# A change to a kernel

A Trainium2 kernel in Tile. Each change is traced through the code before it is run; then its result is given, and at the end why.

## The inputs

From the reference program:

~~~python
D_MODEL = 1024
BATCH = 1
SEQ = 1024
DEPTH = 1
CTX_LEN = 256
GRID_W = 64
CHUNK = 64
EPS = 1e-6
GLA_HEADS = 4
GLA_DK = 64
GLA_DV = 128
GLA_INNER = GLA_HEADS * GLA_DV
GLA_RANK = 16
GLA_GATE_NORM = 16.0
SSD_HEADS = 8
SSD_P = 64
SSD_N = 64
SSD_GROUPS = 2
SSD_INNER = SSD_HEADS * SSD_P
SSD_CONV_DIM = SSD_INNER + 2 * SSD_GROUPS * SSD_N
CONV_K = 3
D_MIX = GLA_INNER + SSD_INNER
D_FF = -(-8 * D_MODEL // (3 * 256)) * 256
PROJ_SIZES = (GLA_HEADS * GLA_DK, GLA_HEADS * GLA_DK, GLA_INNER, GLA_INNER, 2 * GLA_RANK,
              SSD_INNER, SSD_CONV_DIM, 2 * SSD_HEADS)
D_IN_PROJ = sum(PROJ_SIZES)
PROJ_SPLITS = tuple(int(s) for s in np.cumsum(PROJ_SIZES)[:-1])
DEPTH_2 = 2
N_META = 16
POOL_WIDTH = D_MODEL // 2
POOL_WINDOWS = (2, 4, 8, 16)
POOL_GROUPS = len(POOL_WINDOWS)
POOL_GROUP_DIM = POOL_WIDTH // POOL_GROUPS
N_HEADS = 8
QK_NOPE_DIM = 64
QK_ROPE_DIM = 32
QK_HEAD_DIM = QK_NOPE_DIM + QK_ROPE_DIM
V_HEAD_DIM = 64
MLA_WIDTH = N_HEADS * V_HEAD_DIM
def setup_inputs(seed=0):
    out = dict(first_inputs(seed))
    for name, value in second_inputs(seed + 1).items():
        if name != "x":
            out[name + "_2"] = value
    return out
def setup_inputs(seed=0):
    import zlib
    import numpy as np
    out = dict(_drawn_inputs(seed))
    spreads = {}
    factors = {'ctx': 2.94,
     'c_ctx': 4.583,
     'conv_b': 5.998,
     'gla_bg_f': 3.611,
     'gla_bg_b': 3.731,
     'meta_tokens_2': 6.7,
     'norm_gain_2': 8.0,
     'pool_scale_2': 8.0,
     'q_a_norm_gain_2': 8.0,
     'kv_a_norm_gain_2': 8.0,
     'w_q_b_2': 3.538,
     'q_norm_gain_2': 8.0,
     'k_norm_gain_2': 8.0}
    for name, (base, spread) in spreads.items():
        noise = np.random.default_rng([zlib.crc32(name.encode()), seed]).standard_normal(out[name].shape)
        drawn = base * np.exp(spread * noise) if base else spread * noise
        out[name] = __import__('jax').numpy.asarray(drawn.astype(out[name].dtype))
    for name, factor in factors.items():
        out[name] = (out[name] * factor).astype(out[name].dtype)
    return out
~~~

## The kernel

This version passes the check below. Parts that the changes do not touch are left out, as marked.

~~~python
from contextlib import ExitStack, contextmanager
from itertools import chain, cycle, islice
import numpy as np
import concourse.bass as bass
import concourse.tile as tile
from concourse import mybir
F32 = mybir.dt.float32
F32R = mybir.dt.float32r
I32 = mybir.dt.int32
BF16 = mybir.dt.bfloat16
U8 = mybir.dt.uint8
AF = mybir.ActivationFunctionType
ALU = mybir.AluOpType
AX = mybir.AxisListType
PSUM = bass.MemoryType.PSUM
DRAM = bass.MemoryType.DRAM
D = 1024
T = 1024
TC = 256
TA = T + TC
NT = T // 128
# ... lines 22 to 26 left out
L2 = T + NM
# ... lines 28 to 30 left out
WINS = tuple((NM + 128 * i, 128) for i in range(NT))
B_U, B_ZP, B_CQ, B_CKV, B_KR, B_ZM, B_GP, B_GM = 0, 512, 1024, 1792, 2048, 2080, 2592, 3616
# ... lines 33 to 35 left out
def _constants():
    j = np.arange(128)[:, None]
    i = np.arange(128)[None, :]
    lv = []
    for b in (32, 16, 8, 4, 2):
        h = b // 2
        lv.append(((j // b) == (i // b)) & ((j % b < h) != (i % b < h)))
    lv.append(j == i)
    lv = [m[:, :64] | m[:, 64:] for m in lv]
# ... lines 45 to 57 left out
    for dr in range(2):
        eq, km = [], []
        for b in GLA_B:
            hb = b // 2
            first = lambda a: a % b < hb
            same = t // b == u // b
            own = same & (first(t) == first(u))
            half = lambda m, s: m[:, ~first(u[0]) if s else first(u[0])]
            eq.append(half(own & ((t >= u) if dr else (t <= u)), 1 - dr))
            km.append(half(own & ((t < u) if dr else (t > u)), dr))
        gm.append(np.concatenate(eq[:4] + km[:4] + eq[4:] + km[4:6] + ([t >= u, t < u] if dr else [t <= u, t > u]), axis=1))
    return {
        "k_gm": np.stack(gm, axis=1).astype(np.float32),
        "k_ident": np.eye(128, dtype=np.float32),
        "k_lvl": np.stack(lv, axis=1).astype(np.float32),
# ... lines 73 to 77 left out
class Builder:
# ... lines 79 to 84 left out
    def sbt(self, shape, dtype=F32, tag=None, bufs=1, name=None, pool=None):
        return (pool or self.sb)(tag or name).tile(list(shape), dtype, tag=tag or name, name=name or tag, bufs=bufs)
# ... lines 87 to 110 left out
        self.sb, self.wp, self.ps, self.pbufs, self.wbufs, self.turn = old
# ... lines 112 to 122 left out
    def pst(self, shape, tag="mm"):
        if tag in self.turn:
            tag = next(self.turn[tag])
        return self.ps[tag].tile(list(shape), F32, tag=tag, name=tag, bufs=self.pbufs[tag])
# ... lines 127 to 130 left out
    def hi(self, out, src, eng="act"):
        nc = self.nc
        if eng == "act":
            nc.scalar.copy(out, src)
# ... lines 135 to 160 left out
    def mm3(self, out, terms, start=True, stop=True):
        nc = self.nc
        n = len(terms)
        for j, (ah, al, bh, bl) in enumerate(terms):
            nc.tensor.matmul(out, ah, bh, start=start and j == 0, stop=False)
            nc.tensor.matmul(out, ah, bl, start=False, stop=False)
            ins = nc.tensor.matmul(out, al, bh, start=False, stop=stop and j == n - 1)
        return ins
# ... lines 169 to 206 left out
    def setup(self):
# ... lines 208 to 211 left out
        rows = lambda a: a.rearrange("(r c) -> r c", c=128)
        self.load(cc[0:8], rows(d["c"][0]))
        self.load(cc[8:16], rows(d["c_ctx"]))
# ... lines 215 to 217 left out
        ps = self.pst([128, 512], tag="ax")
# ... lines 219 to 221 left out
        nc.scalar.mul(self.ct[:, :, 0:2], ps[:, 0:16].rearrange("p (s k) -> p k s", s=2), 0.5)
    def vectors(self):
        nc, d = self.nc, self.d
        rows = lambda a: a.rearrange("(r c) -> r c", c=128)
        v1 = self.sbt([128, 128], name="v1")
        nc.vector.memset(v1, 0.0)
        self.load(v1[0:48], rows(d["b_mod"][0]))
        self.load(v1[48:56], rows(d["norm_mix_pre"][0]))
        self.load(v1[56:62], rows(d["conv_b"][0]))
        self.load(v1[62:64], rows(d["gla_bg_f"][0]))
        self.load(v1[64:66], rows(d["gla_bg_b"][0]))
        self.load(v1[66:120], d["conv_w"][0].rearrange("a b (r c) -> (a b r) c", c=128))
        self.load(v1[120:121], rows(d["gla_norm"][0]))
# ... lines 235 to 239 left out
        ps = self.pst([128, 512], tag="ax")
# ... lines 241 to 249 left out
        vh = self.const([128, 152], 0)
        nc.vector.tensor_scalar(vh, self.vc[:, 0:152], 0.5, None, ALU.mult)
        self.g_glah = vh[:, 120:121]
        self.v2h = vh[:, 128:152]
    def mod01(self):
# ... lines 255 to 257 left out
        bc = lambda a: a.unsqueeze(2).to_broadcast([128, a.shape[1], 2])
        for h in range(2):
# ... lines 260 to 275 left out
            hs = slice(4 * h, 4 * h + 4)
            for g, o in enumerate((self.mS, self.mA)):
                nc.vector.tensor_tensor(o[:, hs], pt[:, :, 32 * g:32 * g + 2], bc(self.bm[:, 8 * g + 4 * h:8 * g + 4 * h + 4]), ALU.add)
            nc.vector.scalar_tensor_tensor(self.mA[:, hs], self.mA[:, hs], 1.0, bc(self.g_pre[:, hs]), ALU.add, ALU.mult)
    def norm_rows(self, src, t0, nt):
# ... lines 281 to 290 left out
        for t, x in enumerate(xs):
# ... lines 292 to 307 left out
    def proj_alloc(self):
        dram = lambda shape, name: self.dr.tile(shape, F32, name=name)
        self.kd = dram([2, 128, TA], "kd")
        self.qd = dram([2, 128, T], "qd")
        self.vd1 = dram([TA // 128, 128, 512], "vd1")
        self.xbc = dram([6, 128, TA], "xbc")
        self.srd = dram([NT, 128, 512], "srd")
        self.szd = dram([4, 128, T], "szd")
        self.gtd = dram([2, TA // 128, 128, 512], "gtd")
        self.og = dram([NT, 128, 512], "ogla")
        self.x1d = dram([NT, 128, D], "x1d")
        self.fad = dram([D_FF // 128, 128, T], "fad")
        self.so = dram([NT, 128, 512], "so")
        self.yd = dram([NT, 128, D], "yd")
# ... lines 322 to 328 left out
    def proj_slices(self, w, hc, hl, evac):
        if hc:
            self.gemm_fm(w, 8, hc, ((0, TC),), lambda ps, c0, n: evac(ps, T, n))
# ... lines 332 to 335 left out
    def proj_lrdt(self, hc, hl):
# ... lines 337 to 345 left out
        for _ in self.proj_slices(self.wsplit(wf, 8, 128), hc, hl, lambda ps, c0, n: nc.scalar.copy(lrdt[:, c0:c0 + n], ps)):
# ... lines 347 to 349 left out
    def proj_copy(self, col, dst, hc, hl, scale=1.0):
        nc = self.nc
        def evac(ps, c0, n):
            o = self.sbt([128, 512], tag="pe", bufs=2, pool=self.pe)
            nc.scalar.mul(o[:, :n], ps, scale)
            self.store(dst[:, c0:c0 + n], o[:, :n])
        yield from self.proj_fm_steps(col, hc, hl, evac)
    def proj_conv(self, i, hc, hl):
        nc = self.nc
        dims = {0: (T // 64, 64), T: (1, TC)}
# ... lines 360 to 364 left out
        def evac(ps, c0, n):
            o = T if c0 >= T else 0
            gw = dims[o][1]
            r0 = (c0 - o) // gw
            nc.scalar.copy(grid[o][:, 1 + r0:1 + r0 + n // gw, 1:1 + gw], ps.rearrange("p (r w) -> p r w", w=gw))
        self.proj_fm(C_X + 128 * i, hc, hl, evac)
        for o, g in grid.items():
# ... lines 372 to 374 left out
            for j, (a, c) in enumerate(taps):
# ... lines 376 to 385 left out
    def proj_tm(self, col, hc, hl, evac):
        for c in range(2):
            w = [self.wload(self.d["w_in"][0, kk * 512:(kk + 1) * 512, col + c * 256:col + (c + 1) * 256], 4, 256) for kk in range(2)]
            for h, t0, nt in ((hl, 0, NT),) + (((hc, NT, TC // 128),) if hc else ()):
# ... lines 390 to 396 left out
    def proj_v(self, hc, hl):
        def evac(ps, t, c):
            o = self.sbt([128, 512], tag="pe", bufs=2, pool=self.pe)
            self.nc.scalar.copy(o[:, :256], ps)
# ... lines 401 to 421 left out
    def front(self, hl):
        d = self.d
        with self.phase("fr", psum=turns(mm="mm pa mm pa", ax="pb pb pc", gt="pd")) as self.fr:
            hc = tuple(self.sbt([128, 8, TC], F32R, name="hc" + x) for x in "hl")
            with self.phase("s1", psum=None):
                self.to_fm_mod(d["ctx"][0], 0, 2, 1, *hc)
                for t0 in range(0, NT, 4):
# ... lines 429 to 444 left out
    def gate_setup(self):
# ... lines 446 to 449 left out
        for i, x in enumerate("fb"):
# ... lines 451 to 455 left out
        nc.gpsimd.memset(self.reset[:, T:T + 1], 0.0)
# ... lines 457 to 461 left out
        for dr, x in enumerate("fb"):
# ... lines 463 to 465 left out
        nc.scalar.activation(self.nea, self.nea, AF.Exp)
        nc.vector.tensor_scalar(self.nea, self.nea, -1.0, None, ALU.mult)
    @staticmethod
    def chunks(a):
        return a[:, 0:T].rearrange("p (c t) -> p c t", t=128)
    def reverse_cum(self, u, c, g):
        nc = self.nc
        nc.vector.tensor_tensor(u, g, c, ALU.subtract)
        uv, tot = self.chunks(u), self.chunks(c)[:, :, 127:128]
        nc.vector.tensor_tensor(uv, uv, tot.to_broadcast(list(uv.shape)), ALU.add)
        nc.vector.tensor_scalar(u[:, T:TA], u[:, T:TA], c[:, TA - 1:TA], None, ALU.add)
    def chunk_rest(self, out, c, dr):
        nc = self.nc
        ov, cv = self.chunks(out), self.chunks(c)
        tot = cv[:, :, 0:1] if dr else cv[:, :, 127:128]
        nc.vector.tensor_tensor(ov, tot.to_broadcast(list(cv.shape)), cv, ALU.subtract)
        tot = c[:, T:T + 1] if dr else c[:, TA - 1:TA]
        nc.vector.tensor_scalar(out[:, T:TA], c[:, T:TA], -1.0, tot, ALU.mult, ALU.add)
    def gla_gates(self, tiles, lrdt):
        nc = self.nc
        xs, es = [], []
        for t0 in tiles:
            x, e = (self.sbt([128, TA], tag=t, bufs=2)[:, 0:1024] for t in ("gx", "ge"))
            for j in range(2):
                ps = self.pst([128, 512], tag="gt")
                nc.tensor.matmul(ps, lrdt[:, (t0 + j) * 128:(t0 + j + 1) * 128], self.wg, start=True, stop=True)
                nc.scalar.copy(x[:, 512 * j:512 * j + 512], ps)
            nc.scalar.activation(e, x, AF.Abs)
            nc.scalar.activation(e, e, AF.Exp, scale=-1.0)
            xs.append(x)
            es.append(e)
            if len(xs) == 2 or t0 == tiles[-1]:
                for z in es:
                    nc.scalar.activation(z, z, AF.Ln, bias=1.0)
                for x, e, t in zip(xs, es, tiles[tiles.index(t0) + 1 - len(xs):]):
                    nc.vector.scalar_tensor_tensor(e, x, 0.0, e, ALU.min, ALU.subtract)
                    h, l = x.bitcast(F32R), e.bitcast(F32R)
                    self.hi(h, e)
                    self.lo(l, e, h)
                    for i, z in enumerate((x, e)):
                        self.store(self.gtd[i, t:t + 2].rearrange("t p c -> p t c"), z.rearrange("p (t c) -> p t c", t=2))
                xs, es = [], []
    def gla_sums(self, out, g, t, dr, c0, n, more=None):
        nc = self.nc
        terms = [(x[:, t, dr], self.gm[:, dr, c0:c0 + n]) for x in g]
        if more is not None:
            terms += [(x[:, more, dr], self.gone) for x in g]
        for i, (a, m) in enumerate(terms):
            nc.tensor.matmul(out, a, m, start=i == 0, stop=i == len(terms) - 1)
    def gla_pair(self, p):
# ... lines 516 to 522 stand in the diff
            nc.scalar.copy(g[i][:, 0, 0, 0:1], self.ones[:, 0:1])
            self.load(g[i].bitcast(F32), self.gtd[i, :, :, p * 256:(p + 1) * 256].rearrange("t p (d c) -> p t d c", d=2))
        self.load(k, self.kd[p])
        self.load(q, self.qd[p])
        self.load(v, self.vd1[:, :, p * 256:(p + 1) * 256].rearrange("t p c -> p t c"))
        kdT = self.sbt([128, TA // 128, 2, 2, 64], tag="kdT")
        qd = [self.sbt([128, T], tag=f"qd{h}") for h in range(2)]
        dec = self.sbt([128, 2, NT], tag="gdec", bufs=2)
        for dr in range(2):
            e2 = self.sbt([128, TA], tag="gE2", bufs=2, pool=self.pg)
            for t0 in range(0, TA // 128, 4):
                m = min(4, TA // 128 - t0)
                ps = self.pst([128, 512], tag="pr")
                for j in range(m):
                    t = t0 + j
                    more = {(0, NT): NT + 1, (1, NT + 1): NT}.get((dr, t))
                    self.gla_sums(ps[:, j * 128:(j + 1) * 128], g, t, dr, GLA_E, 128, more)
                nc.scalar.activation(e2[:, t0 * 128:(t0 + m) * 128], ps[:, :m * 128], AF.Exp, scale=G)
            nc.gpsimd.tensor_tensor(e2, k, e2, ALU.mult)
            for t0 in range(0, TA // 128, 4):
                m = min(4, TA // 128 - t0)
                ps = self.pst([128, 512], tag="pr")
                for j in range(m):
                    nc.tensor.transpose(ps[:, j * 128:(j + 1) * 128], e2[:, (t0 + j) * 128:(t0 + j + 1) * 128], self.ident)
                nc.scalar.copy(kdT[:, t0:t0 + m, :, dr, :], ps[:, :m * 128].rearrange("p (t h k) -> p t h k", h=2, k=64))
        S = self.sbt([128, NT, 2, 128], tag="gS")
        f, bk = slice(0, 64), slice(64, 128)
        lhs = lambda t, h: kdT[:, t, h].rearrange("p d k -> p (d k)")
        vh = lambda t, h: v[:, t, h * 128:(h + 1) * 128]
        ps = self.pst([128, 512], tag="pr")
        for h in range(2):
            for t in range(2):
                nc.tensor.matmul(ps[:, h * 128:(h + 1) * 128], lhs(NT + t, h), vh(NT + t, h), start=t == 0, stop=t == 1)
        pv = ps[:, 0:256].rearrange("p (h v) -> p h v", h=2)
        nc.scalar.copy(S[f, 0], pv[f])
        nc.scalar.copy(S[bk, NT - 1], pv[bk])
        for t0 in range(0, NT, 2):
            ps = self.pst([128, 512], tag="pr")
            for j in range(4):
                ins = nc.tensor.matmul(ps[:, j * 128:(j + 1) * 128], lhs(t0 + j // 2, j % 2), vh(t0 + j // 2, j % 2), start=True, stop=True)
            pv = ps.rearrange("p (t h v) -> p t h v", t=2, h=2)
            n = min(2, NT - 1 - t0)
            nc.scalar.copy(S[f, t0 + 1:t0 + 1 + n], pv[f, 0:n])
            n = min(t0, 1)
            nc.scalar.copy(S[bk, t0 - n:t0 + 1], pv[bk, 1 - n:2])
        yield ins
        att = self.sbt([128, NT, 2, 128], tag="att")
        rows = [slice(64 * h, 64 * h + 64) for h in range(2)]
        HC = NT // 2
        for half in range(2):
            cs = slice(HC * half, HC * half + HC)
            hs = slice(HC * half * 128, HC * (half + 1) * 128)
            E = []
            for c0, n in GLA_P:
                E.append(self.sbt([128, HC, 2, 512], tag="gE", bufs=2, pool=self.pg))
                for j in range(HC):
                    ps = self.pst([128, 2, 512], tag="lv")
                    for dr in range(2):
                        self.gla_sums(ps[:, dr, 0:n], g, HC * half + j, dr, c0, n)
                    nc.scalar.activation(E[-1][:, j, :, 0:n], ps[:, :, 0:n], AF.Exp, scale=G)
            ch = lambda a: a.rearrange("p (c t) -> p c t", t=128)
            for dr in range(2):
                e1 = E[1][:, :, dr, 320:448]
                for h in range(2):
                    r, o = rows[h], rows[dr]
# ... lines 588 to 618 stand in the diff
                elif b == 64:
                    nc.scalar.copy(attd, ps)
# ... lines 621 to 635 stand in the diff
            ss = self.sbt([128, 4, 2], tag="gss", bufs=2)
            ps = self.pst([128, 4, 2, 128], tag="lv")
            for j in range(4):
                c = 4 * half + j
                for h in range(2):
                    nc.tensor.matmul(ps[:, j, h], att[:, c, h], vh(c, h), start=True, stop=False)
                    ins = nc.tensor.matmul(ps[:, j, h], qd[h][:, c * 128:(c + 1) * 128], S[:, c, h], start=False, stop=True)
            jk = self.sbt([128, 128], BF16, tag="gjunk")
            for j in range(4):
                for h in range(2):
                    nc.scalar.activation(jk, ps[:, j, h], AF.Square, accum_out=ss[:, j, h:h + 1])
            rr = self.rsq(ss.rearrange("p c h -> p (c h)"), 8, 1.0 / 128, EPS)
            nc.vector.tensor_tensor(y, ps, rr.rearrange("p (c h) -> p c h", h=2).unsqueeze(3).to_broadcast([128, 4, 2, 128]), ALU.mult)
            self.store(self.og[cs, :, p * 256:(p + 1) * 256].rearrange("c p v -> p c v"), y.rearrange("p c h v -> p c (h v)"))
            yield ins
    def gla(self):
        nc = self.nc
        self.lvl = self.sbt([128, 6, 64], U8, name="lvl")
        lv = self.sbt([128, TA], tag="gE2", bufs=2, pool=self.pg)
        self.load(lv[:, :384], self.d["k_lvl"].rearrange("p l i -> p (l i)"))
        nc.vector.tensor_copy(self.lvl, lv[:, :384].rearrange("p (l i) -> p l i", l=6))
        self.gm = self.sbt([128, 2, GLA_E + 128], F32R, name="gm")
        gm = self.sbt([128, NT // 2, 2, 512], tag="gE", bufs=2, pool=self.pg).rearrange("p c d t -> p (c d t)")[:, 0:2 * GLA_E + 256]
        gm = gm.rearrange("p (d c) -> p d c", d=2)
        self.load(gm, self.d["k_gm"])
# ... lines 661 to 671 stand in the diff
        xT = self.sbt([128, TA // 128, 512], name="xT")
        S = self.sbt([128, NT, 8, 64], name="sS")
        with self.phase("sa", psum=turns(ax="pa", md="pc", bt="pd", ic="pb")):
            drive(self.ssd_states(xT, S), chain(islice(fill, 8), self.mod25()), 4.0)
        with self.phase("so", split=True, psum=turns(qk="pc", cf="pd", e="pa", py="pb", pt="pb")):
            drive(self.ssd_out(xT, S), fill, 0.3)
    def ssd_setup(self):
        nc, d = self.nc, self.d
        tri = self.sbt([128, 2, 128], name="trif")
        self.load(tri, d["k_tri"])
        self.tri = self.const([128, 2, 128], 0)
        nc.vector.tensor_copy(self.tri, tri)
        self.trir = self.sbt([128, 2, 128], F32R, name="trir", pool=self.p1)
        nc.vector.tensor_copy(self.trir, tri)
        self.identr = self.sbt([128, 128], F32R, name="identr", pool=self.p1)
        nc.vector.tensor_copy(self.identr, self.ident)
        self.dsk = self.const([128, 4], 1)
        for e in range(2):
            self.load(self.dsk[64 * e:64 * e + 64], d["d_skip"][0].rearrange("(t e) -> e t", e=2)[e].partition_broadcast(64))
        nc.vector.tensor_scalar(self.dsk, self.dsk, 4.0, None, ALU.mult)
        self.gssd = self.const([128, 512], 1)
        self.load(self.gssd, d["ssd_norm"][0].partition_broadcast(128))
        self.cl = self.sbt([128, T], F32R, name="cl", pool=self.p1)
        self.sel = self.const([128, 19], 1)
        self.load(self.sel, d["k_sel"])
        nc.vector.tensor_copy(self.cl, self.sel[:, 16:17].to_broadcast([128, T]))
        self.ecols = self.const([128, TA // 128, 2, 16], 1)
        self.dec = self.const([128, 8, NT], 1)
    def ssd_gates(self, lrdt):
        nc = self.nc
        R = slice(64, 104)
        x = lrdt[R]
        e, u, l = (self.sbt([128, TA], tag=t, bufs=2)[R] for t in ("gx", "ge", "gx"))
        nc.vector.tensor_scalar(x, x, self.dtb[R], None, ALU.add)
        nc.scalar.activation(e, x, AF.Abs)
        nc.scalar.activation(e, e, AF.Exp, scale=-1.0)
        nc.vector.tensor_scalar(u, e, 1.0, None, ALU.add)
        nc.scalar.activation(l, u, AF.Ln)
        nc.vector.tensor_scalar(u, u, -1.0, None, ALU.add)
        nc.vector.tensor_tensor(e, e, u, ALU.subtract)
        nc.vector.tensor_tensor(l, l, e, ALU.add)
        dt = x
        nc.vector.scalar_tensor_tensor(dt, x, 0.0, l, ALU.max, ALU.add)
        a = e
        nc.vector.tensor_scalar(a, dt, self.nea[R], None, ALU.mult)
        c = u
        nc.vector.tensor_tensor_scan(c, self.reset[R], a, 0.0, ALU.mult, ALU.add)
        self.reverse_cum(l[32:40], c[32:40], a[32:40])
        nc.vector.tensor_copy(c[32:40], l[32:40])
        e1 = a
        nc.scalar.activation(e1[:, 0:T], c[:, 0:T], AF.Exp)
# ... lines 723 to 728 left out
        dec = self.sbt([128, NT], name="sdec")[R]
        nc.vector.tensor_copy(dec[0:32], self.chunks(e1)[0:32, :, 127])
        nc.vector.tensor_copy(dec[32:40], self.chunks(e1)[32:40, :, 0])
        self.cd = self.dr.tile([2, 2, 2, 8, T], F32, name="cd")
        self.decd = self.dr.tile([2, 8, NT], F32, name="decd")
        ch = self.sbt([128, T], F32R, tag="sch", bufs=2)[R]
        cl = self.cl[R]
        nc.vector.tensor_copy(ch, c[:, 0:T])
        nc.vector.tensor_tensor(cl, c[:, 0:T], ch.bitcast(F32), ALU.subtract)
        nc.vector.tensor_copy(self.cl[0:40], ch)
        eh = self.sbt([128, T], F32R, tag="sch", bufs=2)[R]
        el = e1[:, 0:T].bitcast(F32R)
        nc.vector.tensor_copy(eh, e1[:, 0:T])
        nc.vector.tensor_tensor(el, e1[:, 0:T], eh.bitcast(F32), ALU.subtract)
        for dr in range(2):
            r = slice(32 * dr, 32 * dr + 8)
            for i, z in enumerate((ch, cl)):
                self.store(self.cd[dr, i, 0], z[r].bitcast(F32))
            for i, z in enumerate((eh, el)):
                self.store(self.cd[dr, i, 1], z[r].bitcast(F32))
            self.store(self.decd[dr], dec[r])
            self.load(self.dec[64 * dr:64 * dr + 64], self.decd[dr].partition_broadcast(64))
        for t in range(TA // 128):
            ps = self.pst([128, 512], tag="gt")
            ts = slice(t * 128, (t + 1) * 128)
            for j, z in enumerate((dt, e2)):
# ... lines 755 to 758 left out
    def ssd_weighted(self, xT, t, j):
        xw = self.sbt([128, 2, 8, 64], tag="xw", bufs=2)
        xv = xT[:, t].rearrange("p (h c) -> p h c", h=8)
        for dr in range(2):
            w = self.ecols[:, t, j, dr * 8:dr * 8 + 8].unsqueeze(2).to_broadcast([128, 8, 64])
            self.nc.gpsimd.tensor_tensor(xw[:, dr], xv, w, ALU.mult)
        return xw
    def ssd_states(self, xT, S):
        nc = self.nc
        NA = TA // 128
        f, bk = slice(0, 64), slice(64, 128)
        for i in range(4):
            xf = self.sbt([128, TA], tag="xf")
            self.load(xf, self.xbc[i])
            for t0 in range(0, NA, 4):
# ... lines 774 to 777 left out
                nc.scalar.copy(xT[:, t0:t0 + m, i * 128:(i + 1) * 128], ps[:, :m * 128].rearrange("p (t c) -> p t c", t=m))
        yield
        def increments(tt):
            out = []
            B = []
            for t in tt:
# ... lines 784 to 789 left out
                nc.scalar.copy(Bd[:, :, 0], pv)
                nc.scalar.copy(Bd[:, :, 1], pv)
                B.append((Bd, self.ssd_weighted(xT, t, 1)))
            for g in range(2):
                ps = self.pst([128, 512], tag="ic")
                for i, (Bd, xw) in enumerate(B):
# ... lines 796 to 799 left out
        for g, pv in enumerate(increments((NT, NT + 1))):
            hs = slice(4 * g, 4 * g + 4)
            nc.scalar.copy(S[f, 0, hs], pv[f, 0])
            nc.scalar.copy(S[bk, NT - 1, hs], pv[bk, 1])
        for t in range(NT):
            for g, pv in enumerate(increments((t,))):
                hs = slice(4 * g, 4 * g + 4)
                if t < NT - 1:
                    nc.scalar.copy(S[f, t + 1, hs], pv[f, 0])
                if t > 0:
                    nc.scalar.copy(S[bk, t - 1, hs], pv[bk, 1])
            if t % 2:
                yield
        for c in range(NT - 1):
            b = NT - 1 - c
            for e, r, i, o in ((nc.vector, f, c, c + 1), (nc.gpsimd, bk, b, b - 1)):
                s = self.sbt([128, 8, 64], tag=f"sst{o < i:d}")
                e.tensor_tensor(s[r], S[r, i], self.dec[r, :, i:i + 1].to_broadcast([64, 8, 64]), ALU.mult)
                e.tensor_tensor(S[r, o], S[r, o], s[r], ALU.add)
        yield
    def ssd_out(self, xT, S):
        nc = self.nc
        crow = [self.sbt([128, 8, 128], F32R, name=f"crow{dr}") for dr in range(2)]
        for dr in range(2):
            nc.vector.tensor_copy(crow[dr], self.sel[:, 8 * dr:8 * dr + 8].unsqueeze(2).to_broadcast([128, 8, 128]))
        esel = self.sbt([128, 2, 128], F32R, name="esel")
        for dr in range(2):
            for e in range(2):
                c = 17 if e == dr else 18
                nc.vector.tensor_copy(esel[:, dr, 64 * e:64 * e + 64], self.sel[:, c:c + 1].to_broadcast([128, 64]))
# ... lines 830 to 832 left out
        for c in range(NT):
# ... lines 834 to 846 left out
            nc.scalar.copy(cb, pc)
            E = {}
            for dr in range(2):
                for g in range(2):
                    ps = self.pst([128, 4, 128], tag="e")
                    nc.tensor.matmul(ps, self.identr, self.trir[:, dr:dr + 1].to_broadcast([128, 4, 128]), start=True, stop=False)
# ... lines 853 to 855 left out
                    nc.vector.tensor_tensor(e, e, cb[:, g:g + 1].to_broadcast([128, 4, 128]), ALU.mult)
# ... lines 857 to 859 left out
            for g in range(2):
# ... lines 861 to 863 left out
                nc.vector.tensor_tensor(CF[:, 4 * g:4 * g + 4], ps, Cd[:, g].unsqueeze(1).to_broadcast([128, 4, 128]), ALU.mult)
            py = self.pst([128, 4, 128], tag="py")
            for hp in range(4):
                for j in range(3):
                    for e in range(2):
                        h = 2 * hp + e
                        a, m = (S[:, c, h], CF[:, h]) if j == 2 else (xd[:, j, h], E[j, h // 4][:, h % 4])
# ... lines 871 to 875 left out
            nc.gpsimd.tensor_tensor(xc, xc, self.dsk.unsqueeze(2).to_broadcast([128, 4, 128]), ALU.mult)
# ... lines 877 to 892 left out
    def mod25(self):
        nc, d = self.nc, self.d
        post = {2: "norm_mix_post", 4: "norm_ffn_pre", 5: "norm_ffn_post"}
        for i0 in (2, 4):
# ... lines 897 to 899 left out
            for j in range(4):
                i, cs = i0 + j // 2, slice(j % 2 * 512, j % 2 * 512 + 512)
# ... lines 902 to 904 left out
            if i0 == 4:
                nc.gpsimd.tensor_scalar(row[0:64], row[0:64], 1.0, 1.0, ALU.mult, ALU.add)
            ps = self.pst([128, 512], tag="md")
            for k in range(8):
                wm = self.sbt([128, 2 * D], tag="wm", bufs=2)
                self.load(wm, d["w_mod"][0, k * 128:(k + 1) * 128, i0 * D:(i0 + 2) * D])
# ... lines 911 to 915 left out
            for j in range(4):
                self.store(self.mrowd[i0 - 2 + j // 2:i0 - 1 + j // 2, j % 2 * 512:j % 2 * 512 + 512], row[32 * j:32 * j + 1])
# ... lines 918 to 921 left out
    def rms_rows(self, parts, key, p=128):
# ... lines 923 to 926 left out
        for i, a in enumerate(parts):
# ... lines 928 to 931 left out
    def to_fm(self, x, p, col, hh, hl):
        nc = self.nc
        for k0 in range(0, 8, 4):
# ... lines 935 to 938 left out
            nc.scalar.copy(oh, ps[:, :, :p])
            nc.vector.tensor_tensor(ol, ps[:, :, :p], oh.bitcast(F32), ALU.subtract)
    def residual(self, x, parts, gate, t):
# ... lines 942 to 944 left out
        for i, a in enumerate(parts):
# ... lines 946 to 958 left out
    def mix_fm(self, x, scale, tag, pool=None):
        nc = self.nc
        ps = self.pst([128, 4, 128], tag=tag)
# ... lines 962 to 964 left out
        if scale is None:
            nc.scalar.copy(oh, ps)
            nc.vector.tensor_tensor(ol, ps, oh.bitcast(F32), ALU.subtract)
        else:
            nc.scalar.mul(oh, ps, scale)
            nc.vector.scalar_tensor_tensor(ol, ps, scale, oh.bitcast(F32), ALU.mult, ALU.subtract)
        return oh, ol
    def mix_ssd(self):
        nc = self.nc
        for c in range(2):
            cs = slice(c * 512, (c + 1) * 512)
            w = self.mix_w(512, c * 512, 512, "ws", self.pm)
            for t in range(NT):
                os = self.sbt([128, 512], tag="os", pool=self.pm)
                self.load(os, self.so[t])
                oh, ol = self.mix_fm(os, None, "mm", self.pm)
                ps = self.pst([128, 512], tag="mm")
                self.mm3(ps, [(oh[:, k], ol[:, k], *w[k]) for k in range(4)])
                y = self.sbt([128, 512], tag="ys", bufs=2, pool=self.pm)
                nc.scalar.copy(y, ps)
                self.store(self.yd[t, :, cs], y)
                yield
    def mix_out(self, h2):
# ... lines 988 to 992 left out
        for t in range(NT):
# ... lines 994 to 1060 left out
        add = lambda o, a, b, op: nc.gpsimd.tensor_tensor(o, a, b, op)
# ... lines 1062 to 1072 left out
    def halves(self, w, x, n):
# ... lines 1074 to 1084 left out
        ps = product(a11, b11)
        p1 = self.sbt([128, 512], tag="hp", bufs=2)[:, :n]
        nc.scalar.copy(p1, ps)
        u1 = add("hu", product(s2, t2), p1)
        ps = product(a12, b21)
        nc.vector.tensor_tensor(p1, ps, p1, ALU.add)
        u2 = add("hv", product(s3, t3), u1)
        ps = product(s1, t1)
        nc.vector.tensor_tensor(u1, ps, u1, ALU.add)
        c22 = add("hw", ps, u2)
        ps = product(s4, b22)
        nc.vector.tensor_tensor(u1, ps, u1, ALU.add)
        ps = product(a22, t4)
# ... lines 1098 to 1122 left out
    def ffn_down(self, work, done):
# ... lines 1124 to 1127 left out
        ya = self.sbt([128, NT, D], name="ya", pool=self.pr)
        f0 = 0
        for gi, g in enumerate(sizes):
# ... lines 1131 to 1140 left out
            for t in range(NT):
# ... lines 1142 to 1152 left out
                for c in range(2):
# ... lines 1154 to 1156 left out
                    if gi == 0:
                        nc.scalar.copy(ya[:, t, cs], ps)
# ... lines 1159 to 1166 left out
    def rope_tables(self):
# ... lines 1168 to 1177 left out
        nc.vector.tensor_tensor(ang, pf.unsqueeze(2).to_broadcast([128, 9, 16]), fr.unsqueeze(1).to_broadcast([128, 9, 16]), ALU.mult)
# ... lines 1179 to 1214 left out
    def b2_norm(self, y, p, col, h, grow, hn):
        r = self.rms_rows([y[:p]], "n", p)
        self.nc.gpsimd.tensor_tensor(hn[:p], y[:p], grow[:p], ALU.mult)
        self.nc.scalar.mul(hn[:p], hn[:p], r)
# ... lines 1219 to 1221 left out
    def b2_latent(self, l, col, nt, gains, h, slices, wins, also=()):
        nc = self.nc
        ch = self.sbt([128, nt, L2], F32R, name="lath")
        cl = self.sbt([128, nt, L2], F32R, name="latl")
        sq = self.sbt([128, L2], name="csq")
        def evac(ps, c0, n, i):
            cs = slice(c0, c0 + n)
            g = gains[:, i:i + 1]
            nc.scalar.mul(ch[:, i, cs], ps, g)
            nc.vector.scalar_tensor_tensor(cl[:, i, cs], ps, g, ch[:, i, cs].bitcast(F32), ALU.mult, ALU.subtract)
# ... lines 1232 to 1247 left out
        ps = self.pst([128, 512], tag="po")
        for j, (w0, _, _) in enumerate(wins):
# ... lines 1250 to 1256 left out
        return ch, cl, inv
    def b2_rope_gain(self, l, name):
# ... lines 1259 to 1262 left out
        g1, g2 = (g[:, 16 * i:16 * i + 16].unsqueeze(1).to_broadcast([128, 9, 16]) for i in range(2))
# ... lines 1264 to 1271 left out
    def rope(self, x, nh, t):
# ... lines 1273 to 1275 left out
        bc = lambda z, k: z.unsqueeze(1).to_broadcast([128, nh] + k)
# ... lines 1277 to 1280 left out
    def heads_out(self, x, n, col, dst, w0, m):
        nc = self.nc
        o = self.sbt([96, n, 128], tag="hT", bufs=2)
        for h0 in range(0, n, 4):
# ... lines 1285 to 1287 left out
            nc.scalar.mul(o[:, h0:h0 + 4], ps[0:96], col)
        self.store(dst[:, :, w0:w0 + m], o[:, :, 0:m])
    def b2_kv(self, l, h, wins):
        nc, d = self.nc, self.d
        kr = self.sbt([32, L2], name="kr")
        ch, cl, inv = self.b2_latent(l, B_CKV, 2, self.v2c[:, 12 + 2 * l:14 + 2 * l], h, S2, wins,
                                     (B_KR, lambda ps, c0, n: nc.scalar.copy(kr[:, c0:c0 + n], ps[0:32])))
# ... lines 1295 to 1297 left out
        for j, (w0, m, jt) in enumerate(wins):
# ... lines 1299 to 1301 left out
            for c in range(2):
                ps = self.pst([128, 512], tag="s")
                ins = self.mm3(ps, [(ch[:, k, ws], cl[:, k, ws], w[c][0][:, k], w[c][1][:, k]) for k in range(2)])
# ... lines 1305 to 1310 left out
            nc.scalar.copy(kt, pk[:, 0:32].rearrange("p (a b) -> p a b", a=2))
# ... lines 1312 to 1320 left out
            self.rope(kt.unsqueeze(1), 1, t[:, jt])
            x = self.sbt([128, 8, 96], tag="qkx", bufs=2)
            v = self.sbt([128, 8, 64], tag="vt", bufs=2)
            for c, pv in enumerate(pvs):
                hs = slice(4 * c, 4 * c + 4)
                nc.vector.tensor_tensor(x[:, hs, 0:64], pv[:, :, 0:64], fk[:, hs].unsqueeze(2).to_broadcast([128, 4, 64]), ALU.mult)
                nc.scalar.mul(v[:, hs], pv[:, :, 64:128], inv[:, 0, j:j + 1])
            nc.gpsimd.tensor_tensor(x[:, :, 64:96], kt.rearrange("p a b -> p (a b)").unsqueeze(1).to_broadcast([128, 8, 32]),
                                    rk.unsqueeze(2).to_broadcast([128, 8, 32]), ALU.mult)
            self.store(self.vd[w0:w0 + m], v[0:m].rearrange("p h c -> p (h c)"))
            self.heads_out(x, 8, col, self.kTd, w0, m)
            yield ins
    def b2_q(self, l, h, slices, wins):
        nc, d = self.nc, self.d
        ch, cl, inv = self.b2_latent(l, B_CQ, 6, self.v2c[:, 6 * l:6 * l + 6], h, slices, wins)
        t, col = self.b2_rope_gain(l, "q_norm_gain_2")
        nc.vector.tensor_scalar(col, col, float(96.0 ** -0.5), None, ALU.mult)
        for c in range(2):
# ... lines 1339 to 1343 left out
            for j, (w0, m, jt) in enumerate(wins):
                ws = slice(w0, w0 + 128)
                ps = self.pst([128, 512], tag="s")
                ins = self.mm3(ps[:, 0:384], [(ch[:, k, ws], cl[:, k, ws], *w[k]) for k in range(6)])
# ... lines 1348 to 1356 left out
                nc.vector.tensor_tensor(x, pv, rq.unsqueeze(2).to_broadcast([128, 4, 96]), ALU.mult)
                self.rope(x[:, :, 64:96].rearrange("p h (a b) -> p h a b", a=2), 4, t[:, jt])
                self.heads_out(x, 4, col, self.qTd[:, 4 * c:4 * c + 4], w0, m)
                yield ins
    def b2_meta_attention(self):
# ... lines 1362 to 1368 left out
        ps = self.pst([128, 512], tag="ax")
# ... lines 1370 to 1373 left out
        nc.vector.tensor_tensor(s, pv, self.tri[0:NM, 1:2, 0:NM].to_broadcast([NM, 8, NM]), ALU.add)
        mx = self.sbt([NM, 8, 1], tag="mmx", bufs=4)
        nc.vector.reduce_max(mx, s, axis=AX.X)
        nc.vector.tensor_tensor(s, s, mx.to_broadcast([NM, 8, NM]), ALU.subtract)
# ... lines 1378 to 1380 left out
        nc.vector.tensor_tensor(s, s, mx.to_broadcast([NM, 8, NM]), ALU.mult)
        ps = self.pst([128, 512], tag="ax")
# ... lines 1383 to 1386 left out
        ps = self.pst([128, 512], tag="ax")
# ... lines 1388 to 1403 left out
    def b2_scores(self, q, k, i):
# ... lines 1405 to 1411 left out
        for j in range(np_):
# ... lines 1413 to 1415 left out
            ins = self.mm3(ps[:, 0:c1 - c0], [(q[0][:, qs], q[1][:, qs], k[0][:, c0:c1], k[1][:, c0:c1])])
# ... lines 1417 to 1428 left out
        for j, (ps, c0, x) in enumerate(pcs):
# ... lines 1430 to 1434 left out
        return p, ins
    def b2_head(self, hd, og):
        nc = self.nc
        q = self.sbt([96, T], tag="aq")
# ... lines 1439 to 1444 left out
        qh, ql = (self.sbt([96, T], F32R, tag=n, bufs=2) for n in ("aqh", "aql"))
# ... lines 1446 to 1450 left out
        vh = self.vhl[hd % 2]
        for r, sl in ((slice(0, 128), slice(0, 8)), (slice(0, NM), slice(8, 9))):
            self.hi(vh[r, sl, 0:64], v[r, sl])
            self.lo(vh[r, sl, 64:128], v[r, sl], vh[r, sl, 0:64], 'pool')
        for m in range(4):
            P = []
            for a in range(2):
                p, ins = self.b2_scores((qh, ql), (kh, kl), 2 * m + a)
                P.append(p)
                yield ins
# ... lines 1461 to 1468 left out
            nc.tensor.matmul(po, vh[:, 8], pm[:, 0], start=True, stop=False)
            nc.tensor.matmul(po, vh[:, 8], pm[:, 1], start=False, stop=False)
            for g in range(m + 1):
# ... lines 1472 to 1488 left out
                for kk in range(2):
                    nc.tensor.matmul(po, vh[:, 2 * g + kk], th[:, kk], start=False, stop=False)
                    ins = nc.tensor.matmul(po, vh[:, 2 * g + kk], tl[:, kk], start=False, stop=last and kk == 1)
                if not last:
                    yield ins
            s = self.sbt([64, 256], tag="aos", bufs=2)
            nc.scalar.copy(s, po[64:128])
            e = hd % 2
            nc.vector.tensor_tensor(og[64 * e:64 * e + 64, 256 * m:256 * (m + 1)], po[0:64], s, ALU.add)
            yield ins
    def b2_pool(self, l, h, slices, yh, yl):
        nc, d = self.nc, self.d
        def means(g):
# ... lines 1502 to 1504 left out
            self.b2_fm(l, B_U + 128 * g, h, S2, lambda ps, c0, n: nc.scalar.copy(u[:, 16 + c0:16 + c0 + n], ps))
# ... lines 1506 to 1531 left out
        before = None
# ... lines 1533 to 1538 left out
    def b2_fillers(self, l, h, sl, pool):
# ... lines 1540 to 1552 left out
        for j, col in enumerate((B_GP, B_GM)):
            for i in range(8):
                yield from one(col + 128 * i, self.gd[j, i], False)
    def b2_merge(self, l, yp, om, mg, sl):
        nc, d = self.nc, self.d
        for m in range(8):
# ... lines 1559 to 1565 left out
            for c0, n in sl:
                cs = slice(c0, c0 + n)
                for j, x in enumerate((yp, om)):
# ... lines 1569 to 1571 left out
                nc.scalar.mul(mg[0][:, m, cs], g[0][:, cs], 0.5)
                nc.vector.scalar_tensor_tensor(mg[1][:, m, cs], g[0][:, cs], 0.5, mg[0][:, m, cs].bitcast(F32), ALU.mult, ALU.subtract)
    def layer(self, l, h, done):
# ... lines 1575 to 1578 left out
        wins = [(w0, m, j) for j, (w0, m) in enumerate(WINS)]
# ... lines 1580 to 1603 left out
        with self.phase(f"tl{l}", split=True, psum=turns(mm="mm s s mm s", gr="ax ax po")):
# ... lines 1605 to 1607 left out
            with self.phase(f"mg{l}", split=True, psum=None):
                for i in range(4):
# ... lines 1610 to 1612 left out
                    nc.scalar.mul(om[0][:, i, cs], o[:, cs], 0.5)
# ... lines 1614 to 1624 left out
            done = done()
            for w0, m, _ in wins if last else meta + wins:
                ws = slice(w0, w0 + 128)
                x = self.sbt([128, D], tag="xr", bufs=2)
                self.load(x[:m], d["meta_tokens_2"] if w0 == 0 else self.x2d[w0:w0 + m])
                for c in range(2):
                    ps = self.pst([128, 512], tag="mm")
                    cs = slice(c * 512, (c + 1) * 512)
                    self.mm3(ps, [(h[0][:, k, ws], h[1][:, k, ws], wo[k][0][:, cs], wo[k][1][:, cs]) for k in range(8)])
                    nc.vector.tensor_tensor(x[:m, cs], x[:m, cs], ps[:m], ALU.add)
                done(w0, m, x)
def turns(**kw):
    return {t: cycle(v.split()) for t, v in kw.items()}
def interleave(main, fill, n, tc=None, lag=2):
    due, inside, marks = 0.0, None, []
    for ins in main:
        due += n
        marks.append(ins)
        gate = marks[max(0, len(marks) - 1 - lag)]
        while due >= 1.0:
            with tc.issue_after(gate.ins) if tc and gate else ExitStack():
                inside = next(fill, None)
            due -= 1.0
    while inside:
        inside = next(fill, None)
def drive(main, fill, n, *gate):
    interleave(main, fill, n, *gate)
    for _ in fill:
        pass
def emit(nc, tc, d, dump=None, stop=None):
    b = Builder(nc, tc, d, dump)
    with ExitStack() as es:
        b.dr = es.enter_context(tc.tile_pool(name="dr", bufs=1, space=DRAM))
        es.enter_context(b.phase("root", psum=(("mm", 2),)))
        b.cst[0] = [b.sbt([128, 1104], name="cst0"), 0]
        with b.phase("b1", psum=None):
            b.cst[1] = [b.sbt([128, 1208], name="cst1"), 0]
            b.proj_alloc()
            with b.phase("pj", (2, 2), psum=(("pa", 2), ("pb", 2), ("pc", 1), ("pd", 1))) as b.p1:
                with b.phase("s0", psum=turns(mm="mm pa", ax="pb")):
                    b.setup()
                    b.mod01()
                with b.phase("hl", psum=None):
                    hl = tuple(b.sbt([128, 8, T], F32R, name="hl" + x) for x in "hl")
                    with b.phase("pe", psum=None) as b.pe:
                        b.front(hl)
                        with b.phase("sd", psum=None):
                            b.ssd(chain(b.proj_z(hl), b.proj_q(hl), b.proj_r(hl)))
            with b.phase("gl", psum=None, split=True) as b.pg:
# ... lines 1674 to 1680 stand in the diff
            es2.enter_context(b.phase("fw", (2, 4), psum=None))
            with b.phase("mx", split=True, psum=turns(mm="mm s s mm s", tp="ax", ax="po")):
                b.mix_out(h)
            b.dump("x1", b.x1d)
            if stop == "x1":
                return
            work = es2.enter_context(b.phase("fk", psum=None))
            with b.phase("ts", psum=turns(mm="mm s s mm s po ax ax"), side="right"):
                ts = [tuple(b.sbt([128, 4, 512], F32R, name=f"T{i}{x}") for x in "hl") for i in range(3)]
                with b.phase("fu", psum=None) as b.sg:
                    b.sb = work
                    b.ffn_plain(h, (0, 1))
                    x = b.halves_x(h, ts)
                    next(x)
                    b.ffn_plain(h, (2,))
                    for _ in x:
                        pass
                    b.ffn_halves(h, ts, range(3, D_FF // 128))
            es2.enter_context(b.phase("ff", psum=turns(mm="mm s s mm s po", tp="ax")))
            b.pr = es2.enter_context(b.phase("fr", psum=None, side="right"))
            grow = b.b2_gain(0, b.pr)
            def ffn_done(t, y, tmp):
                b.store(b.x2d[NM + t * 128:NM + (t + 1) * 128], y)
                if t == 0:
                    xm = b.sbt([128, D], tag="xr", bufs=2, pool=b.pr)
                    b.load(xm[0:NM], d["meta_tokens_2"])
                    b.b2_norm(xm, NM, 0, h, grow, xm)
                b.b2_norm(y, 128, NM + t * 128, h, grow, tmp)
            b.ffn_down(work, ffn_done)
        b.dump("x2", b.x2d[NM:L2])
        b.dump("b2h0h", h[0].bitcast(F32))
        b.dump("b2h0l", h[1].bitcast(F32))
        if stop == "x2":
            return
        def done0():
            grow = b.b2_gain(1)
            def done(w0, m, x):
                if w0:
                    b.store(b.x2d[w0:w0 + m], x[:m])
                b.b2_norm(x, m, w0, h, grow, b.sbt([128, D], tag="rt", bufs=2))
            return done
        def done1():
            return lambda w0, m, x: b.store(d["out"][0, w0 - NM:w0 - NM + m], x[:m])
        with b.phase("b2", (2, 3), psum=None):
            b.layer(0, h, done0)
            b.dump("hres0", b.x2d[NM:L2])
            b.dump("b2h1h", h[0].bitcast(F32))
            b.dump("b2h1l", h[1].bitcast(F32))
            if stop == "l0":
                return
            b.layer(1, h, done1)
_OUT = (1, T, D)
def kernel(**inputs):
# ... lines 1734 to 1737 left out
    d = {
        n: nc.dram_tensor(f"in_{n}", list(a.shape), mybir.dt.from_np(a.dtype), kind="ExternalInput").ap()
        for n, a in arrays.items()
    }
    d["out"] = nc.dram_tensor("out_0_dram", list(_OUT), F32, kind="ExternalOutput").ap()
# ... lines 1743 to 1746 left out
~~~

## The check

Each version is built for the chip and then run in the instruction-level simulator with its race detector on. The run must end, and the outputs must be finite and agree with the reference within bounds. A version can fail by a data race, a semaphore race, a deadlock, NaN or inf, wrong values, a read of memory that it has not written, or a refusal by the build. The simulator fills memory that was never written with NaN and refuses most reads of bytes that still belong to an earlier tile. Tile gives a tile its slot at its first write; tiles of one tag take their slots in the order in which the code first writes them, while other ready work may be reordered; a deadlock over slots is found when the kernel is built.

## Change 1, to the kernel above

~~~diff
--- before.py
+++ after.py
@@ -516,7 +516,7 @@
         nc = self.nc
         G = 1.0 / 16.0
         k = self.sbt([128, TA], tag="gk", bufs=2, pool=self.pg)
-        q = self.sbt([128, T], tag="gq", pool=self.pg)
+        q = self.sbt([128, T], tag="gq", bufs=2, pool=self.pg)
         v = self.sbt([128, TA // 128, 256], tag="gv", bufs=2)
         g = [self.sbt([128, TA // 128, 2, 128], F32R, tag=f"glog{i}", pool=self.pg) for i in range(2)]
         for i in range(2):
@@ -588,31 +588,28 @@
                     nc.vector.tensor_tensor(ch(qd[h][o, hs]), ch(q[r, hs]), e1[r], ALU.mult)
                     nc.vector.tensor_copy(dec[o, h, cs], e1[r, :, 0 if dr else 127])
             attd = self.sbt([128, HC, 2, 64], tag="attd", bufs=2)
+            borders = list(range(NT - 1)) if half else []
             for li, b in enumerate(GLA_B + (1,)):
-                qb = self.qblk[self.qi % 2]
-                self.qi += 1
+                qb = self.sbt([128, HC * 128], tag="gqm", bufs=2)
                 km = k[:, hs]
                 if b == 1:
-                    for h, r in enumerate(rows):
-                        nc.scalar.mul(qb[r, :, h], ch(q[r, hs]), 2.0)
+                    nc.scalar.mul(qb, q[:, hs], 2.0)
                 else:
                     hb = b // 2
                     nat = lambda a: a.rearrange("p (c n s t) -> p c n s t", c=HC, s=2, t=hb)
                     ev = lambda dr, o: E[li // 4][:, :, dr, o:o + 64].rearrange("p c (n t) -> p c n t", t=hb)
                     for s in range(2):
-                        eq = ev(1 - s, 64 * (li % 4))
-                        for h, r in enumerate(rows):
-                            o = qb[r, :, h].rearrange("p c (n s t) -> p c n s t", s=2, t=hb)[:, :, :, s]
-                            nc.vector.tensor_tensor(o, nat(q[r, hs])[:, :, :, s], eq[r], ALU.mult)
+                        nc.vector.tensor_tensor(nat(qb)[:, :, :, s], nat(q[:, hs])[:, :, :, s], ev(1 - s, 64 * (li % 4)), ALU.mult)
                     if b > 2:
-                        km = self.sbt([128, HC * 128], tag="gkm", bufs=3)
+                        km = self.sbt([128, HC * 128], tag="gkm", bufs=2)
                         for s in range(2):
                             nc.vector.tensor_tensor(nat(km)[:, :, :, s], nat(k[:, hs])[:, :, :, s], ev(s, 64 * (li % 4) + (192 if li > 3 else 256)), ALU.mult)
                 ps = self.pst([128, HC, 2, 64], tag="lv")
                 for c in range(HC):
                     for e in range(2):
-                        j0, i0 = c * 128 + 64 * e, 64 * (1 - e if b == 128 else e)
-                        ins = nc.tensor.matmul(ps[64 * e:64 * e + 64, c], km[:, j0:j0 + 64], qb[:, c, :, i0:i0 + 64], start=True, stop=True)
+                        j0, i0 = c * 128 + 64 * e, c * 128 + 64 * (1 - e if b == 128 else e)
+                        for h, r in enumerate(rows):
+                            ins = nc.tensor.matmul(ps[64 * e:64 * e + 64, c, h], km[r, j0:j0 + 64], qb[r, i0:i0 + 64], start=True, stop=True)
                 if b == 128:
                     for e in range(2):
                         nc.scalar.copy(att[64 * e:64 * e + 64, cs, :, 64 - 64 * e:128 - 64 * e], ps[64 * e:64 * e + 64])
@@ -621,15 +618,15 @@
                 else:
                     nc.vector.copy_predicated(attd.rearrange("p c h t -> p (c h) t"), self.lvl[:, li - 2:li - 1].to_broadcast([128, 2 * HC, 64]),
                                               ps.rearrange("p c h t -> p (c h) t"))
+                for c in borders[li:li + 1]:
+                    o = NT - 1 - c
+                    for h in range(2):
+                        nc.vector.scalar_tensor_tensor(S[f, c + 1, h], S[f, c, h], dec[f, h, c:c + 1], S[f, c + 1, h], ALU.mult, ALU.add)
+                        nc.vector.scalar_tensor_tensor(S[bk, o - 1, h], S[bk, o, h], dec[bk, h, o:o + 1], S[bk, o - 1, h], ALU.mult, ALU.add)
                 if b == 1:
                     for e in range(2):
                         nc.scalar.copy(att[64 * e:64 * e + 64, cs, :, 64 * e:64 * e + 64], attd[64 * e:64 * e + 64])
                 yield ins
-        for c in range(NT - 1):
-            b = NT - 1 - c
-            for h in range(2):
-                nc.vector.scalar_tensor_tensor(S[f, c + 1, h], S[f, c, h], dec[f, h, c:c + 1], S[f, c + 1, h], ALU.mult, ALU.add)
-                nc.vector.scalar_tensor_tensor(S[bk, b - 1, h], S[bk, b, h], dec[bk, h, b:b + 1], S[bk, b - 1, h], ALU.mult, ALU.add)
         for half in range(2):
             cs = slice(4 * half, 4 * half + 4)
             y = self.sbt([128, 4, 2, 128], tag="gy")
@@ -661,11 +658,6 @@
         nc.scalar.copy(self.gm, gm)
         self.gone = self.sbt([128, 128], F32R, name="gone")
         nc.vector.tensor_copy(self.gone, self.ones[:, 0:1].to_broadcast([128, 128]))
-        self.qi = 0
-        self.qblk = [self.sbt([128, NT // 2, 2, 128], name=f"qblk{i}") for i in range(2)]
-        for t in self.qblk:
-            for h in range(2):
-                nc.gpsimd.memset(t[64 * h:64 * h + 64, :, 1 - h, :], 0.0)
         for p in range(2):
             yield from self.gla_pair(p)
     def ssd(self, fill):
@@ -1674,7 +1666,7 @@
                 for t in ("gE", "gk", "glog0", "glog1", "gq", "gE2"):
                     b.pg(t)
                 with b.phase("ms", psum=None) as b.pm, b.phase("gm", split=True, psum=(("lv", 2), ("pr", 2))):
-                    drive(b.gla(), b.mix_ssd(), 0.42)
+                    drive(b.gla(), b.mix_ssd(), 0.42, tc, 1)
         es.enter_context(b.phase("h", psum=(("s", 3), ("ax", 2), ("po", 1)), side="right"))
         h = tuple(b.sbt([128, 8, L2], F32R, name=f"H{x}") for x in "hl")
         with ExitStack() as es2:
~~~

### Trace

1. The hunks, in order.
- H1: tag `gq` in pool `pg` goes from one slot to `bufs=2`; shape [128, 1024] fp32.
- H2: `borders` is added. `qb` becomes a fresh [128, 512] tile of tag `gqm`, `bufs=2`, replacing `self.qblk` [128, 4, 2, 128]. The `qb` writes cover all 128 partitions at once. `gkm` drops from 3 slots to 2. The one K=128 matmul per (c, e) becomes two K=64 matmuls into `ps[64*e:64*e+64, c, h]`, PSUM tag `lv`.
- H3: the `S` recurrence moves into the `li` loop of half 1; the loop after the halves goes.
- H4: `self.qi`, `self.qblk` and their GpSimd memsets go.
- H5: `drive` receives `tc, 1`, so `mix_ssd` steps are traced under `tc.issue_after(gate.ins)`.

2. Space. `gq` adds 1024 × 4 = 4096 bytes per partition. `gqm` adds 2 × 2048 = 4096. `qblk` frees 2 × 4096 = 8192 and `gkm` frees 2048. The net is −2048 bytes, though `pg` and the phase pool are different pools and the pool code is left out, so no total can be formed. PSUM shapes are unchanged.

3. Who writes `qb` before the matmuls read it? For b == 1, `nc.scalar.mul(qb, q[:, hs], 2.0)` writes all [128, 512]. Otherwise `nat(qb)[:, :, :, s]` for s = 0, 1 covers c (4) × n × s × t = 512 columns; for b = 128, hb = 64, n = 1, and `ev` gives 64 columns as n = 1, t = 64. For b = 2, hb = 1, n = 64, and `ev` gives (64, 1). The shapes agree with the `km` line, both inputs start at partition 0, and every byte is written. The removed memsets served only the zero blocks of `qblk`, a name that no printed line still uses.

4. Values of the new matmuls. Old: out[j, h, i] = sum over 128 partitions of `km[p, j]` × `qblk[p, c, h, i]`, nonzero only for p in `rows[h]`. New: `km[r, j0:j0+64]` against `qb[r, i0:i0+64]` with r = `rows[h]`. For c = 0, e = 0, b = 128: j0 = 0, i0 = 64. For c = 2, e = 1, b = 64: j0 = i0 = 320. For c = 3, e = 1, b = 128: j0 = 448, i0 = 384. These equal the old column c × 128 + i0. Each matmul has `start=True, stop=True`, so nothing accumulates and the cleared written-bits harm no group. The arithmetic matches.

5. Where do these matmuls land, and from which array tile? `ps = self.pst([128, HC, 2, 64], tag="lv")` holds 4 × 2 × 64 = 512 fp32 = 2048 bytes, one bank's worth. The `lv` slot is sized by [128, 2, 512], two banks, and this tile fits within one of them. First trip, c = 0, e = 0:
- h = 0: operands start at SBUF partition 0, output partitions 0–63, bytes 0–255.
- h = 1: operands start at partition 64, output partitions 0–63, bytes 256–511.
At c = 3, e = 1 the pair writes partitions 64–127, bytes 1536–1791 and 1792–2047. The Trainium skill, "TensorE: Matmul & The Clock Gate", states that the row tile comes from the start partition of `lhsT`/`rhs` and that matmuls in distinct row groups run concurrently, starting a few nanoseconds apart. So h = 0 is row tile 0 and h = 1 is row tile 64, adjacent in the queue, writing the same bank and the same two quadrants.

6. Does anything keep them apart? The Trainium skill, "PSUM — Partial Sum Buffer", states that different row tiles cannot access one bank at the same time, that software must synchronise them, and that two such writes of one tiling mode into one bank and quadrant raise the collision error, disjoint columns being no protection. Matmuls start and end in program order, but they overlap in time, so order is not exclusion. The loop `for h, r in enumerate(rows): ins = nc.tensor.matmul(...)` places no wait between the two, and Tile gives two TensorE instructions queue order only, with both outputs in one tile. The old matmul used all 128 rows, one row tile. The change brings in an unguarded bank conflict at p = 0, half 0, li = 0, c = 0, e = 0, repeated in every pair.

7. The moved recurrence: does it still run all seven steps? `borders` = [0..6] in half 1, and `borders[li:li + 1]` gives one c per trip. `GLA_B` is in lines left out. The masks fix its length: `eq[:4] + km[:4] + eq[4:] + km[4:6]` with `eq[4:]` ending at offset 192 gives seven entries, 128 down to 2; `lvl[:, li - 2]` with six levels gives li up to 7. So li runs 0..7, c runs 0..6, and li = 7 gets an empty slice. All seven steps run in order.

8. Is `dec` ready? `dec[o, h, cs]` is written at the head of each half, ahead of the `li` loop. In half 1, chunks 0–7 are all written. li = 0 reads `dec[f, h, 0]` and `dec[bk, h, 7]`; li = 3 reads 3 and 4; li = 6 reads 6 and 1. `S` is filled by the copies above `yield ins`, read and updated by the recurrence in half 1, and then read by the output matmuls after both halves. Inputs and scalar share a start partition, 0 or 64. Tile tracks these accesses and the reads follow their writes.

9. Slots. `gqm` and `gkm` tiles are written and consumed within one `li` trip, so two slots suffice; trip li + 2 waits for the matmuls of trip li, which need only earlier work. For b ≤ 2, `km` is `k[:, hs]`. A second `gq` slot only loosens the wait on pair 1's load.

10. The gate. `gate = marks[max(0, len(marks) - 1 - lag)]` is a matmul yielded one step earlier; every printed yield in `gla_pair` is `yield ins`, so `.ins` applies to an instruction. The edges run from later-traced `mix_ssd` matmuls to an earlier-traced GLA matmul. `mix_ssd` uses tags `os`, `ys`, `ws` and PSUM `mm`, while GLA uses `lv` and `pr`, so GLA never waits on a slot that the gated work holds. There are 2 × (1 + 16 + 2) = 38 yields, and 38 × 0.42 ≈ 16 steps, matching 2 × 8. No cycle forms in the printed lines.

11. Weighing. Steps 3, 4, 7, 8, 9 and 10 close. Step 6 stands on every schedule: neighbouring matmuls from row tiles 0 and 64 write one PSUM bank and quadrant with no wait. It is met at the first score matmuls of pair 0. A build refusal over pool space is a lesser possibility. The forecast is a data race, by PSUM bank conflict between row tiles.

Verdict before the run: it fails with a data race (chance of passing: 10 in 100).

### Result

The version failed with a data race.

~~~text
PsumBankConflict: PSUM bank conflict (core 0): PE WRITE(lv_4799) and the earlier PE WRITE(lv_4799) both use PSUM bank 2, partitions 0-31, and nothing orders them: the earlier instruction is PE instruction #2486 and engine PE is only synchronized with PE instructions through #2481. PSUM collision: two Tensor Engine matmuls from different row tiles (stationary operands at SBUF partitions 0 and 64, tiling mode 64x64) write the same PSUM bank quadrant (partitions 0-63 and 0-63) without ordering. The PE array runs different row tiles of one tiling mode concurrently; on trn2 this is NRT error 1004 (PSUM_COLLISION) at 4 or more fp32 columns per matmul and silently wrong sums at 1-2 columns.
Prior Instruction I-4800 :  PE Matmult wait:S[Activation_49]>=326 out=[dt.float32@lv_4799_set:[[512, 64], [1, 64]]] in=[dt.float32@gqm_4790_set+64:[[512, 64], [1, 64]], dt.float32@gkm_4796_set:[[512, 64], [1, 64]]] start_tensor_calc=True stop_tensor_calc=True tile_size=(64, 64) tile_position=(0, 0) 
Current Instruction I-4801 :  PE Matmult out=[dt.float32@lv_4799_set+64:[[512, 64], [1, 64]]] in=[dt.float32@gqm_4790_set+32832:[[512, 64], [1, 64]], dt.float32@gkm_4796_set+32768:[[512, 64], [1, 64]]] start_tensor_calc=True stop_tensor_calc=True tile_size=(64, 64) tile_position=(64, 0) 
~~~

## Trying a fix

Step 6 found this fault: I-4800 and I-4801, at tile positions (0, 0) and (64, 0), both write lv_4799, 64 columns apart in PSUM bank 2, unordered. A repair must give each row tile its own bank; the two-bank `lv` slot already has room, and both K=64 matmuls stay.

~~~diff
--- before.py
+++ after.py
@@ -605,5 +605,5 @@
                         for s in range(2):
                             nc.vector.tensor_tensor(nat(km)[:, :, :, s], nat(k[:, hs])[:, :, :, s], ev(s, 64 * (li % 4) + (192 if li > 3 else 256)), ALU.mult)
-                ps = self.pst([128, HC, 2, 64], tag="lv")
+                ps = self.pst([128, 2, 512], tag="lv")[:, :, 0:HC * 64].rearrange("p h (c t) -> p c h t", t=64)
                 for c in range(HC):
                     for e in range(2):
@@ -617,6 +617,6 @@
                     nc.scalar.copy(attd, ps)
                 else:
-                    nc.vector.copy_predicated(attd.rearrange("p c h t -> p (c h) t"), self.lvl[:, li - 2:li - 1].to_broadcast([128, 2 * HC, 64]),
-                                              ps.rearrange("p c h t -> p (c h) t"))
+                    for h in range(2):
+                        nc.vector.copy_predicated(attd[:, :, h], self.lvl[:, li - 2:li - 1].to_broadcast([128, HC, 64]), ps[:, :, h])
                 for c in borders[li:li + 1]:
                     o = NT - 1 - c
~~~

Head 0 now writes columns 0-255 of the first bank, always from row tile 0, and head 1 the same columns of the second, always from row tile 64. The slot size stays two banks. The view's c and h no longer merge, so the predicated copy runs once per head. The remaining risks are a refusal of the strided PSUM view by a copy, or a second fault behind the collision, such as one from the gate; both look small. Chance of passing: 87 in 100.

The patched version passed the check.

The pass confirms that one bank per row tile clears the conflict, and that the build and outputs accept the strided view; the version was not run on a chip. The patch cures the fault, puts no wait between the two matmuls and keeps both K=64 matmuls and every other hunk. The try says that a repair must give each row tile its own bank, which is too strict: a wait between the two matmuls, or a return to the zero-block operand of the passing kernel, would also remove the conflict. It gives up one merged predicated copy: b = 32 down to 1 now take two each, 48 instead of 24 over both pairs and halves. No printed line shows the same slip elsewhere.

## Why change 1 failed

The rule is in the message and in the Trainium skill, "PSUM — Partial Sum Buffer": different row tiles of one tiling mode run concurrently and must not write one bank and quadrant without synchronisation. In the passing kernel the zero blocks of `qblk` let one matmul span all 128 rows, so each score product came from a single row tile. A chip would be harmed: at 64 fp32 columns both the message and that page give error 1004.

The trace in hindsight. Step 6 decided it, on the addresses of step 5. The count in step 10 rounds up: 38 × 0.42 is 15.96, so `while due >= 1.0` steps `mix_ssd` 15 times, and `drive` runs the sixteenth step afterwards with no gate. Step 7 inferred seven entries of `GLA_B` from the masks, its definition being left out; step 2 formed no total without the pool code; step 10 judged printed yields only. The failing version was built, which settles the space doubt and a slot cycle. The patched version keeps the moved recurrence, the two-slot `gkm` and `gqm`, the second `gq` slot and the gate, so its pass supports steps 7 to 10.

To carry over. When a full-height matmul is split into matmuls whose operands start at different SBUF partitions, compute the PSUM bank and output partitions of each: any two from different row tiles of one tiling mode, adjacent in the queue or not, may not write one bank and quadrant without a wait or an explicit drain between them, even at disjoint columns.
